# A change to a kernel

A Trainium2 kernel in raw Bass. Each change is traced through the code before it is run; then its result is given, and at the end why.

## The inputs

From the reference program:

~~~python
D_MODEL = 2048
BATCH = 1
SEQ = 256
DEPTH = 1
MEM_LEN = 256
MIX_W = D_MODEL
LRU_W = MIX_W // 4
LRU_BLOCKS = 4
LRU_CONV = 4
LRU_C = 8.0
ML_W = 3 * MIX_W // 8
ML_HEADS = 4
ML_DH = ML_W // ML_HEADS
ML_QKV_BLOCK = 4
ML_CONV = 4
ML_CHUNK = 128
MO_W = MIX_W - LRU_W - ML_W
MO_HEADS = 6
MO_DH = MO_W // MO_HEADS
MOBA_BLOCK = 256
MOBA_TOPK = 3
MOBA_Q_CHUNK = 16
XA_HEADS = 4
XA_DH = 128
XA_W = XA_HEADS * XA_DH
RMS_EPS = 1e-6
LN_EPS = 1e-5
NEG_INF = -1e30
SPLIT_SIZES = (LRU_W, LRU_W, ML_W, ML_W, ML_W, ML_HEADS, ML_HEADS, MO_W, MO_W, MO_W, MO_W)
IN_COLS = sum(SPLIT_SIZES)
SPLIT_POINTS = tuple(int(v) for v in np.cumsum(SPLIT_SIZES)[:-1])
DEPTH_2 = 2
GRID_W = 64
CTX_LEN = 256
N_MIXERS = 2
N_POOL_LAYERS = (DEPTH_2 + N_MIXERS - 1) // N_MIXERS
N_MLA_LAYERS = DEPTH_2 // N_MIXERS
POOL_WIDTH = D_MODEL
POOL_GROUPS = 4
POOL_GROUP_DIM = POOL_WIDTH // POOL_GROUPS
POOL_WINDOWS = (2, 4, 8, 16)
MLA_HEADS = 16
Q_LORA_RANK = 512
KV_LORA_RANK = 512
Q_BLOCK = 128
def setup_inputs(seed=0):
    out = dict(first_inputs(seed))
    for name, value in second_inputs(seed + 1).items():
        if name != "x":
            out[name + "_2"] = value
    return out
def setup_inputs(seed=0):
    import zlib
    import numpy as np
    out = dict(_drawn_inputs(seed))
    spreads = {}
    factors = {'mix_norm_g': 2.87,
     'lru_ba': 8.0,
     'lru_bx': 8.0,
     'ml_conv_b': 5.031,
     'ml_bi': 64.0,
     'ml_norm_g': 7.864,
     'xa_norm_g': 8.0,
     'mem_norm_g': 8.0,
     'ada_b_2': 3.274,
     'pool_b_grp_2': 8.0,
     'mla_q_norm_2': 3.429}
    for name, (base, spread) in spreads.items():
        noise = np.random.default_rng([zlib.crc32(name.encode()), seed]).standard_normal(out[name].shape)
        drawn = base * np.exp(spread * noise) if base else spread * noise
        out[name] = jnp.asarray(drawn.astype(out[name].dtype))
    for name, factor in factors.items():
        out[name] = (out[name] * factor).astype(out[name].dtype)
    return out
~~~

## The kernel

This version passes the check below. Parts that the changes do not touch are left out, as marked.

~~~python
from contextlib import ExitStack
import numpy as np
import concourse.bass as bass
from concourse import mybir
F32 = mybir.dt.float32
F32R = mybir.dt.float32r
ACT = mybir.ActivationFunctionType
ALU = mybir.AluOpType
AX = mybir.AxisListType
P = 128
T = 256
D = 2048
KD = D // P
GW = 512
KC = 4
RMS_EPS = 1e-6
LN_EPS = 1e-5
NEG = -1e30
class Product:
    def __init__(self, name, w, chunks, groups, tiles, seqs, kind, k_groups=1, stride=GW, width=None, pack=None,
                 half=0, src="xs", dest=None, col0=0, korder=None, banks=8, first=None):
        self.name, self.w = name, w
        self.chunks = chunks
        self.groups = groups
        self.tiles = tiles
        self.seqs = seqs
        self.kind = kind
        self.stride = stride
        self.width = width or tiles * P
        self.pack = pack
        self.half = half
        self.src = src
        self.dest = dest
        self.col0 = col0
        self.korder = korder or list(range(chunks))
        self.banks = banks
        self.first = first
        self.primed = 0
        self.two_sums = kind == "sum1"
RINGS = {8: [0, 1, 2, 3, 5, 6, 7], 5: [0, 1, 2, 3, 7], 6: [0, 1, 2, 3, 6, 7], 4: [0, 1, 2, 3]}
def plan(steps):
    chunk = tile = turn = 0
    banks = 8
    count = {"dve": 0, "act": 0}
    last = {}
    for p in steps:
        p.chunk0, p.tile0 = chunk, tile
        p.freed = "act" if p.kind in ("copy1", "copy2", "grp", "gain1", "gain2") else "dve"
        p.free0 = count[p.freed]
        chunk += p.chunks * p.groups
        tile += (p.tiles - 1) * p.groups
        p.bank, p.bank_wait = {}, {}
        if p.banks != banks:
            turn, banks = 0, p.banks
        if p.first is not None:
            turn = p.first
        for i in range(p.groups):
            for n in range(p.tiles):
                if p.banks == 2:
                    bank = 2 * (i % 2) + n // 2
                    count[p.freed] += 1
                    p.bank[i, n], p.bank_wait[i, n] = bank, None if n % 2 else last.get(bank)
                    if n % 2:
                        last[bank] = (p.freed, count[p.freed])
                    continue
                bank = 2 * (i % 2) + n if p.kind == "token" else n if p.banks == 4 else RINGS[p.banks][turn % len(RINGS[p.banks])]
                turn += 1
                count[p.freed] += 1
                p.bank[i, n], p.bank_wait[i, n] = bank, last.get(bank)
                last[bank] = (p.freed, count[p.freed])
    return chunk
def vectors(a):
    v = lambda ap: ap.rearrange("(k p) -> k p", p=P)
    m = lambda ap: ap.rearrange("j (k p) -> (j k) p", p=P)
    return [
        ("mem_g", v(a["mem_norm_g"][0]), 16), ("mix_g", v(a["mix_norm_g"][0]), 16),
        ("c", v(a["c_2"][0]), 16), ("c_ctx", v(a["c_ctx_2"]), 16),
        ("lru_conv_w", m(a["lru_conv_w"][0]), 16), ("xa_g", v(a["xa_norm_g"][0]), 16),
        ("final_g", v(a["final_norm_g"]), 16), ("pre0", v(a["pre_norm_2"][0]), 16),
        ("ada_b0", v(a["ada_b_2"][0]), 48), ("ada_b1", v(a["ada_b_2"][1]), 48),
        ("pre1", v(a["pre_norm_2"][1]), 16), ("post0", v(a["post_norm_2"][0]), 16),
        ("post1", v(a["post_norm_2"][1]), 16),
# ... lines 83 to 100 left out
        self.sem, self.order, self.done = sem, {key: n + 1 for n, key in enumerate(order)}, 0
        self.chain = None
    def inc(self, ins, *key):
        self.done += 1
        assert self.order[key] == self.done, (key, self.order[key], self.done)
        ins.then_inc(self.sem, 1)
        if self.chain:
            self.chain.wait_ge(self.sem, self.done)
    def wait(self, eng, *key):
        eng.wait_ge(self.sem, self.order[key])
def build(nc, a, out):
    w_in, w_out = a["w_in"][0], a["w_out"][0]
    wq, wkv, wo = a["xa_wq"][0], a["xa_wkv"][0], a["xa_wo"][0]
    pw_in, pw_out = a["pool_w_in_2"][0], a["pool_w_out_2"][0]
    mw_in, mw_out, mw_uq, mw_ukv = a["mla_w_in_2"][0], a["mla_w_out_2"][0], a["mla_w_uq_2"][0], a["mla_w_ukv_2"][0]
    kv = Product("kv", wkv, 4, 2, 4, 1, "copy1", half=1, dest=XAK, banks=5)
    win_a = Product("win_a", w_in, 4, 6, 4, 1, "sum1", dest=LX)
    win_b = Product("win_b", w_in, 4, 1, 3, 1, "sum1", dest=LX + 24, col0=6 * GW)
    win_c = Product("win_c", w_in, 4, 6, 4, 1, "copy1", dest=MIXED, col0=3336, banks=4)
# ... lines 120 to 126 stand in the diff
    po = Product("po", pw_out, 4, 4, 4, 2, "gain2", src="mixed", dest=("y", 0), korder=[3, 2, 1, 0], banks=6)
    ckv = Product("ckv", mw_in, 4, 1, 4, 2, "copy2", dest=("y", 4), col0=GW, banks=6)
    kr = Product("kr", mw_in, 4, 1, 1, 2, "copy2", dest=("kr", 0), col0=2 * GW, width=64, pack="twice", banks=6)
    cq = Product("cq", mw_in, 4, 1, 4, 1, "latent1", dest=[32, 34, 36, 38], korder=[3, 2, 1, 0], banks=6)
    GATES = [48 + 2 * k for k in range(8)] + [49 + 2 * k for k in range(8)]
    mg01 = Product("mg01", mw_in, 4, 2, 4, 1, "gate1", dest=GATES[0:8], col0=1088, korder=[3, 2, 1, 0], banks=6)
    mg2 = Product("mg2", mw_in, 4, 1, 4, 1, "gate1", dest=GATES[8:12], col0=1088 + 2 * GW, banks=6)
    mg3 = Product("mg3", mw_in, 4, 1, 4, 1, "gate1", dest=GATES[12:16], col0=1088 + 3 * GW, banks=6, first=2)
    Q_SETS = [[44, 45, 46], [71, 72, 73]]
    KV_SETS = [[32, 34, 36, 38], [40, 67, 42, 69]]
    uq = [Product(f"uq{j}", mw_uq, 1, 1, 3, 1, "copy1", half=1, width=384, pack="heads", col0=384 * j, dest=Q_SETS[j % 2], banks=4)
          for j in range(8)]
    ukv = [Product(f"ukv{j}", mw_ukv, 1, 1, 4, 2, "copy2", src="ps", col0=GW * j, dest=KV_SETS[j % 2], banks=4) for j in range(8)]
    mo = Product("mo", mw_out, 4, 4, 2, 1, "token", width=GW, banks=4)
    pool_chain = [pu[3], pu[2], pg[3], pu[1], pg[2], pu[0], pg[1], pgate[3], pg[0], pgate[2], pgate[1], pgate[0], po]
    products = [kv, win_a, win_b, win_c, mixa, mixo, xq, xo] + pool_chain + [cq, mg01, mg2, ckv, kr, mg3]
    for j in range(8):
        products += [uq[j], ukv[j]]
    products += [mo]
# ... lines 146 to 149 left out
    SPARSE = {kv: {(0, 2): 1, (0, 3): 1, (1, 0): 1, (1, 1): 1},
# ... lines 151 to 153 left out
              xq: {(0, 1): 2, (0, 3): 2}, xo: {(1, 0): 2, (3, 0): 2}}
# ... lines 155 to 166 left out
    with ctx:
# ... lines 168 to 180 left out
        PS = sb("operand_small", [P, KC, 2, 2 * T], F32R)
        XSF = nc.alloc_sbuf_tensor_at("scratch", [P, KD, 2, 2 * T], F32, offset=XS_AT)
        PSF = nc.alloc_sbuf_tensor_at("scratch_small", [P, KC, 2, 2 * T], F32, offset=PS_AT)
        RAW = sb("raw", [P, 2, KC, GW])
        HI = sb("w_high", [P, 2, KC, GW], F32R)
        LO = sb("w_low", [P, 2, KC, GW], F32R)
# ... lines 187 to 210 left out
        PB = [ctx.enter_context(nc.psum_tensor(f"bank{i}", [P, 512], F32)) for i in range(8)]
        raw_ready = [[sem(f"raw_ready{n}{h}") for h in range(2)] for n in range(2)]
        hi_ready, lo_ready, chunk_done, tile_done = sem("hi_ready"), sem("lo_ready"), sem("chunk_done"), sem("tile_done")
        dve_freed, act_freed = sem("bank_freed_dve"), sem("bank_freed_act")
# ... lines 215 to 232 left out
        def sp_chunk(sp, p, i, j):
            c = p.chunk0 + p.chunks * i + j
            slot = c % 2
            cols = slice(p.col0 + p.stride * i, p.col0 + p.stride * i + p.width)
            for h in range(2):
                if c >= 2:
                    sp.wait_ge(lo_ready, 2 * (c - 2) + h + 1)
                row = (p.korder[j] * KC + 2 * h) * P
                src = p.w[row:row + 2 * P, cols].rearrange("(k p) n -> p k n", p=P)
                sp.dma_start(RAW[:, slot, 2 * h:2 * h + 2, 0:p.width], src).then_inc(raw_ready[slot][h], 16)
# ... lines 243 to 249 left out
        def sp_unit(sp, u):
# ... lines 251 to 256 left out
            src = a["ada_w_2"][layer, 2 * part * P:2 * (part + 1) * P, GW * m:GW * (m + 1)]
            sp.dma_start(ARAW[:, us], src.rearrange("(k p) n -> p k n", p=P)).then_inc(ada_loaded[us], 16)
# ... lines 259 to 272 left out
        def act_high(act, p, i, j):
            c = p.chunk0 + p.chunks * i + j
            slot = c % 2
            for h in range(2):
                act.wait_ge(raw_ready[slot][h], 16 * (c // 2 + 1))
                if c >= 2:
                    act.wait_ge(chunk_done, 2 * (c - 2) + h + 1)
# ... lines 280 to 283 left out
        def dve_low(dve, p, i, j):
            c = p.chunk0 + p.chunks * i + j
            slot = c % 2
            for h in range(2):
# ... lines 288 to 292 left out
                ins.then_inc(lo_ready, 1)
        def wait_tile(eng, p, i, n):
            if n < p.tiles - 1:
                eng.wait_ge(tile_done, p.tile0 + n + 1 + (p.tiles - 1) * i)
            else:
                eng.wait_ge(chunk_done, 2 * (p.chunk0 + p.chunks + p.chunks * i))
        def dest_ap(p, i, n):
            if isinstance(p.dest, list):
                if p.seqs == 1:
                    return tile(p.dest[p.tiles * i + n])
                return BIG[:, p.dest[n]:p.dest[n] + 2, :].rearrange("p a t -> p (a t)")
            if isinstance(p.dest, tuple):
                where, t0 = p.dest
# ... lines 306 to 310 left out
                if isinstance(i, int):
                    base += 2 * p.tiles * i
                    return BIG[:, base:base + 2, :].rearrange("p a t -> p (a t)")
                return BIG[:, bass.ds(base + 2 * p.tiles * i, 2), :].rearrange("p a t -> p (a t)")
            base = p.dest + n
            if isinstance(i, int):
                return BIG[:, base + p.tiles * i, :]
            return BIG[:, bass.ds(base + p.tiles * i, 1), :].rearrange("p a t -> p (a t)")
        def act_evac(act, p, i, only=None):
            for n in range(p.tiles) if only is None else [only]:
# ... lines 321 to 323 left out
                elif p.kind == "copy2":
                    wait_tile(act, p, i, n)
                    src = PB[p.bank[i, n]][:, :]
                    d = dest_ap(p, i, n)
                    if p.dest[0] == "pool_u":
                        if p.dest[1] < 3:
                            act.wait_ge(split_lo, splits[f"pp{p.dest[1] + 1}"] + n + 1)
                        src = src.rearrange("p (s t) -> p s t", s=2)
                        d = d[:, :, 8:8 + T]
                    nc.scalar.activation(d, src, ACT.Copy).then_inc(act_freed, 1)
                elif p.kind == "grp":
                    wait_tile(act, p, i, n)
                    k = p.dest[1] + n
# ... lines 337 to 354 left out
                elif p.kind == "gate2":
                    wait_tile(act, p, i, n)
                    if p is pgate[2]:
                        act.wait_ge(split_lo, splits["pp0"] + 4)
# ... lines 359 to 361 left out
        def dve_evac(dve, p, i, only=None):
            for n in range(p.tiles) if only is None else [only]:
# ... lines 364 to 368 left out
                if p.kind == "gate1":
                    dve.wait_ge(gate_ready, p.gate0 + p.tiles * i + n + 1)
                    nc.vector.tensor_tensor(d, d, PB[p.bank[i, n]][:, 0:T], ALU.mult).then_inc(dve_freed, 1)
                elif p.kind == "add1":
                    wait_tile(dve, p, i, n | 1 if p.banks == 2 else n)
# ... lines 374 to 451 left out
        def turned(turn):
            return PB[TURN_BANK[turn]][:, 0:96].rearrange("p (n v m) -> p v m n", n=4, v=2)
        def act_rows(act, turn):
            if turn == 0:
                act.wait_ge(strips_done, (FIRST_ROWS - STRIP0) // 2)
            act.wait_ge(ada_summed, sums_before((STRIP0 // 8 + 1, 12, 20)[turn]))
            rows_ = ROW_COUNT[turn]
            nc.scalar.activation(ROWS[turn][0:rows_, :], PB[4][0:rows_, :], ACT.Copy).then_inc(rows_moved, 1)
# ... lines 460 to 464 left out
        def pool_gate_rows(pool):
            pool.wait_ge(chunk_done, 2 * (mg3.chunk0 + mg3.chunks))
# ... lines 467 to 477 left out
        def pe_rows(pe, turn):
            pe.wait_ge(rows_moved, turn + 1)
            rows_ = ROW_COUNT[turn]
            pick = SUM4[:, :] if turn < 2 else ident[0:rows_, 0:24]
            for n in range(4):
                ins = pe.matmul(PB[TURN_BANK[turn]][:, 24 * n:24 * n + 24], ROWS[turn][0:rows_, n * P:(n + 1) * P], pick,
                                start=True, stop=True, skip_group_check=True)
            ins.then_inc(rows_turned, 1)
        def own_half(p, bank, n):
            at = T * (n % 2) if p.banks == 2 else 0
            return bank[:, at:at + T]
        def pe_block(pe, p, i, j, n, k):
            slot = (p.chunk0 + p.chunks * i + j) % 2
            bank = PB[p.bank[i, n]]
            kk = p.korder[j] * KC + k
            hi, lo = HI[:, slot, k, n * P:(n + 1) * P], LO[:, slot, k, n * P:(n + 1) * P]
            first, last = j == 0 and k == 0, j == p.chunks - 1 and k == KC - 1
            if p.seqs == 1:
                x, out_ = (XS if p.src == "xs" else PS)[:, kk, :, p.half * T:(p.half + 1) * T], own_half(p, bank, n)
                first = first and not (p.banks == 2 and n % 2)
            elif p.src == "mixed":
                x, out_ = PS[:, kk - 12] if kk >= 12 else XS[:, kk], bank[:, :]
            else:
                x, out_ = (XS if p.src == "xs" else PS)[:, kk], bank[:, :]
            if p is cq:
                x, out_ = XS[:, kk, :, 0:T + 2], bank[:, 0:T + 2]
            if p.two_sums:
                pe.matmul(bank[:, :].rearrange("p (s t) -> p s t", s=2), hi, x, start=first, stop=False, skip_group_check=True)
            else:
                pe.matmul(out_, hi, x[:, 0, :], start=first, stop=False, skip_group_check=True)
                pe.matmul(out_, hi, x[:, 1, :], start=False, stop=False, skip_group_check=True)
            return pe.matmul(out_, lo, x[:, 0, :], start=False, stop=last, skip_group_check=True)
        def pe_bank(pe, p, i, n):
            if p.bank_wait[i, n]:
                pe.wait_ge(freed[p.bank_wait[i, n][0]], p.bank_wait[i, n][1])
        def pe_chunk(pe, p, i, j, slab=None):
            c = p.chunk0 + p.chunks * i + j
            for h in range(2):
                pe.wait_ge(lo_ready, 2 * c + h + 1)
                for n in range(p.tiles):
                    if j == 0 and h == 0:
                        pe_bank(pe, p, i, n)
                    for k in (2 * h, 2 * h + 1):
                        ins = pe_block(pe, p, i, j, n, k)
                    if n == p.tiles - 1:
                        ins.then_inc(chunk_done, 1)
                    elif h == 1 and j == p.chunks - 1:
                        ins.then_inc(tile_done, 1)
            if slab is not None:
                pe_modulation(pe, slab)
        def pe_modulation(pe, u):
            if in_strips(u):
                pe_strips(pe, u)
            else:
                pe_ada(pe, u // 8)
        def pe_half(pe, p, j, seq, tiles, last):
            c = p.chunk0 + j
            for h in range(2):
                pe.wait_ge(lo_ready, 2 * c + h + 1)
                for n in tiles:
                    if seq and h == 0:
                        pe_bank(pe, p, 0, n)
                    for k in (2 * h, 2 * h + 1):
                        slot, kk = c % 2, p.korder[j] * KC + k
# ... lines 542 to 546 left out
                if last and n == p.tiles - 1:
                    ins.then_inc(chunk_done, 1)
        def pe_tile(pe, p, n):
            if n == 0:
                pe.wait_ge(lo_ready, 2 * p.chunk0 + 1)
            pe_bank(pe, p, 0, n)
            for k in range(KC):
                if n == 0 and k == 2:
                    pe.wait_ge(lo_ready, 2 * p.chunk0 + 2)
                ins = pe_block(pe, p, 0, 0, n, k)
            if n == p.tiles - 1:
                ins.then_inc(chunk_done, 2)
            else:
                ins.then_inc(tile_done, 1)
        rs = gates = 0
        for p in products:
            if p.kind == "gate2":
                p.steps0, p.gate0 = rs, gates
                rs += p.tiles * p.groups
                gates += p.tiles
            elif p.kind == "gate1":
                p.gate0 = gates
                gates += p.tiles * p.groups
        def slab_after(p, i, j):
            done = [u for u in UNITS[p.name, i, j] if (u % 2 == 0 if in_strips(u) else u % 8 == 7 or u == STRIP0 - 1)]
            return done[0] if done else None
# ... lines 573 to 584 left out
        PRIMED = {"front": [win_c], "cross": [xo]}
        for ps in PRIMED.values():
            for p in ps:
# ... lines 588 to 614 left out
        def pe_product(pe, p, ready=None):
            for i in range(p.groups):
                for j in range(p.chunks):
                    if i == 0 and ready:
                        ready(pe, j)
                    pe_chunk(pe, p, i, j, slab_after(p, i, j))
        TOKT = {0: 32, 1: 48, 2: 48}
        XDEST = {0: CT0, 1: 0, 2: CT0}
        TURNED_BANK = {0: [5, 6], 1: [5, 6], 2: [6, 7]}
        def tok(q):
            return BIG[:, TOKT[q]:TOKT[q] + 16, :].rearrange("p (a k) t -> p a (k t)", a=2)
        def sp_turn(sp, q, src):
            for part in range(4):
                cols = slice(512 * part, 512 * (part + 1))
                sp.dma_start(tok(q)[:, :, cols], src[:, cols].rearrange("(a p) f -> p a f", p=P)).then_inc(tok_in[q][part], 16)
        def pe_turn(pe, q, kk):
            n, banks = 8 * q + kk, TURNED_BANK[q]
            pe.wait_ge(tok_in[q][kk // 2], 16)
            if n >= len(banks):
                pe.wait_ge(tr_free, n - len(banks) + 1)
            for s in range(4):
                k, h = 2 * kk + s // 2, s % 2
                ins = pe.transpose(PB[banks[kk % len(banks)]][:, s * P:(s + 1) * P], tok(q)[:, h, k * P:(k + 1) * P], ident[:, :])
            ins.then_inc(tr_done, 1)
        def act_turn(act, q, kk):
            banks = TURNED_BANK[q]
            act.wait_ge(tr_done, 8 * q + kk + 1)
            d = BIG[:, XDEST[q] + 2 * kk:XDEST[q] + 2 * kk + 2, :].rearrange("p k t -> p (k t)")
            nc.scalar.activation(d, PB[banks[kk % len(banks)]][:, :], ACT.Copy).then_inc(tr_free, 1)
        def src_tiles(n, k, count=1):
            t0, st = n["src"]
# ... lines 646 to 650 left out
        def act_norm_high(act, n, first=0, last=None):
            for k in range(first, n["nk"] if last is None else last):
# ... lines 653 to 657 left out
        def dve_operand(dve, n, first, last):
# ... lines 659 to 665 left out
            for k in range(first, last):
# ... lines 667 to 670 left out
                if k > first:
                    low(k - 1)
            low(last - 1)
        xs_dst = lambda half: (lambda k, part: XS[:, k, part, half * T:(half + 1) * T])
        ps_dst = lambda half: (lambda k, part: PS[:, k, part, half * T:(half + 1) * T])
        vcol = lambda name: (lambda k: V[name][:, k:k + 1])
        mod = lambda r: (lambda k: MODS[:, r, k:k + 1])
        norms = {
            "pre0c": dict(src=(CT0, 1), nk=16, gain=mod(1), shift=mod(3), dst=xs_dst(1), work=56),
            "pre0": dict(src=(0, 1), nk=16, gain=mod(0), shift=mod(2), dst=xs_dst(0)),
            "pre1": dict(src=(0, 1), nk=16, gain=lambda k: mod(0)(k ^ 12), shift=lambda k: mod(2)(k ^ 12),
                         dst=lambda k, part: xs_dst(0)(k ^ 12, part), at=lambda k: k ^ 12),
            "pre1c": dict(src=(CT0, 1), nk=16, gain=mod(1), shift=mod(3), dst=xs_dst(1)),
            "ckv": dict(src=(40, 2), nk=4, gain=vcol("kv_g"), shift=None, dst=ps_dst(0)),
            "ckvc": dict(src=(41, 2), nk=4, gain=vcol("kv_g"), shift=None, dst=ps_dst(1)),
            "cq": dict(src=(32, 2), nk=4, gain=vcol("q_g"), shift=None, dst=xs_dst(1)),
# ... lines 687 to 698 left out
        def load_vectors(eng, part):
            setup.wait(eng, "rows")
            for name, src, n in VEC[0:12] if part == 0 else VEC[12:24]:
                b, r = place[name] // P, place[name] % P
                eng.dma_start(VROW[r:r + n, b * P:(b + 1) * P], src).then_inc(vec_in[part], 16)
# ... lines 704 to 721 left out
        HFX = [BIG[:, 72:76, :], BIG[:, 68:72, :]]
        four_of = lambda t0, q: BIG[:, t0 + 4 * q:t0 + 4 * q + 4, :]
        operand_of = lambda half, q, part: XS[:, 4 * q:4 * q + 4, part, half * T:(half + 1) * T]
        def pe_front(pe):
# ... lines 726 to 745 left out
            for i in range(2):
                for j in range(4):
                    if i == 0:
                        front_dve.wait(pe, "lm", j)
                    pe_chunk(pe, kv, i, j, slab_after(kv, i, j))
# ... lines 751 to 827 left out
        def dve_front(dve):
# ... lines 829 to 848 left out
            def low(key, q):
                front_act.wait(dve, "h" + key, q)
                x, half = (four_of(CT0, q), 1) if key == "m" else (HFX[q % 2], 0)
                st.inc(v.tensor_sub(operand_of(half, q, 1), x, operand_of(half, q, 0).bitcast(F32)), "l" + key, q)
# ... lines 853 to 946 left out
        def dve_conv(dve, st, first, src, dst, w, key):
            first.wait(dve, "c3", key)
            for j in (2, 1, 0):
# ... lines 950 to 952 left out
                st.inc(nc.vector.scalar_tensor_tensor(dst[:, s:T], src[:, 0:T - s], w(j), dst[:, s:T], ALU.mult, ALU.add),
# ... lines 954 to 1013 left out
        split_hi, split_lo = sem("split_high"), sem("split_low")
        splits = {}
        order = [("ml", 6), ("lru", 4), ("mo", 6), ("xo", 4), ("pp3", 4), ("pp2", 4), ("pp1", 4), ("pp0", 4), ("py3", 4), ("py2", 4), ("py1", 4), ("py0", 4)]
        n0 = 0
        for name, n in order:
            splits[name] = n0
            n0 += n
        def act_split(act, name, k, src, dst):
            nc.scalar.activation(dst, src, ACT.Copy).then_inc(split_hi, 1)
        def dve_split(dve, name, k, src, dst, hi):
            dve.wait_ge(split_hi, splits[name] + k + 1)
            nc.vector.tensor_sub(dst, src, hi.bitcast(F32)).then_inc(split_lo, 1)
# ... lines 1026 to 1475 left out
        def pe_middle(pe):
            for c in range(24):
                i, j = divmod(c, 4)
                pe_chunk(pe, win_c, i, j, slab_after(win_c, i, j))
                pe_beside(pe, c)
            pe.wait_ge(split_lo, splits["lru"] + 4)
            for c in range(8):
                i, j = divmod(c, 2)
                pe_chunk(pe, mixa, i, j, slab_after(mixa, i, j))
# ... lines 1485 to 1517 left out
            c = 2 ** int(np.floor(np.log2(n)))
            return pow2(c) + pow2(2 * c)[0::2][:n - c]
        DIST = SMALL[:, 0:2 * T].rearrange("p (q k) -> p q k", q=2)
        dist_in = sem("distances_in")
        scale_o = float(P) ** -0.5
        AST = small[:, 46:56]
        HEADS = 4
        cr_pe = steps("cross_pe", [("v", 0), ("v", 1)] + [("s", h) for h in range(4)]
                      + [("t", 0), ("t", 1), ("o", 0), ("t", 2), ("o", 1), ("t", 3), ("o", 2), ("o", 3)])
        cr_act = steps("cross_act", [("v", 0), ("v", 1), ("e", 0, 0), ("e", 0, 1), ("e", 1, 0), ("e", 1, 1), ("pt", 0),
                                     ("e", 2, 0), ("e", 2, 1), ("pt", 1), ("e", 3, 0), ("e", 3, 1), ("pt", 2), ("pt", 3)])
        cr_dve = steps("cross_dve", [("mx", 0), ("nm", 0), ("mx", 1), ("nm", 1)]
                       + [x for h in range(4) for x in [("rs", h), ("nr", h, 0), ("nr", h, 1)]
                          + ([("mx", h + 2), ("nm", h + 2)] if h < 2 else [])])
        exp_table = sem("exp_table")
        cr_q, cr_k, cr_v = (lambda h: tile(40 + h)), (lambda h: tile(XAK + h)), (lambda h: tile(XAV + h))
        cr_two = lambda n: BIG[:, XAV + 2 * n:XAV + 2 * n + 2, :].rearrange("p a t -> p (a t)")
        cr_stat = lambda h: AST[:, 4 * (h % 2):4 * (h % 2) + 4]
        CL = lambda h: BIG[:, 66 + 2 * (h % 2):68 + 2 * (h % 2), :]
# ... lines 1537 to 1543 stand in the diff
                cr_act.wait(pe, "v", n - 1)
            for m in range(4):
                ins = pe.transpose(PB[7][:, m * P:(m + 1) * P], cr_v(2 * n + m // 2)[:, (m % 2) * P:(m % 2 + 1) * P], ident[:, :])
            cr_pe.inc(ins, "v", n)
# ... lines 1548 to 1553 stand in the diff
                if h >= 2:
                    cr_act.wait(pe, "pt", h - 2)
                for kt in range(2):
                    for qt in range(2):
                        ins = pe.transpose(cr_turned(h)[:, kt * T + qt * P:kt * T + (qt + 1) * P],
                                           CL(h)[:, qt, kt * P:(kt + 1) * P], ident[:, :])
# ... lines 1560 to 1567 stand in the diff
                cr_pe.inc(ins, "o", h)
            for h in range(HEADS):
                pe.wait_ge(dve_freed, xq.free0 + h + 1)
                for qt in range(2):
                    ins = pe.matmul(cr_scores(h)[:, qt * T:(qt + 1) * T], cr_q(h)[:, qt * P:(qt + 1) * P], cr_k(h),
                                    start=True, stop=True, skip_group_check=True)
# ... lines 1574 to 1583 stand in the diff
                m = cr_stat(h)
                cr_dve.wait(act, "nm", h)
                if h >= 2:
                    cr_pe.wait(act, "t", h - 2)
                for qt in range(2):
                    cr_act.inc(s(CL(h)[:, qt, :], cr_scores(h)[:, qt * T:(qt + 1) * T], ACT.Exp, bias=m[:, qt:qt + 1], scale=scale_o,
                                 accum_out=m[:, 2 + qt:3 + qt]), "e", h, qt)
            def turned(h):
                cr_pe.wait(act, "t", h)
                if h >= 2:
                    cr_pe.wait(act, "o", h - 2)
                cr_act.inc(s(CP(h).rearrange("p a t -> p (a t)"), cr_turned(h)[:, :], ACT.Copy), "pt", h)
            def high(h):
                cr_pe.wait(act, "o", h)
                act_split(act, "xo", h, cr_out(h)[:, 0:T], cr_operand(h, 0))
            s(small[:, 63:64], EPS, ACT.Exp).then_inc(exp_table, 1)
            prime(act, "cross", act_high)
            exponentials(0)
            exponentials(1)
# ... lines 1603 to 1612 left out
        def dve_cross(dve):
# ... lines 1614 to 1625 left out
            def low(h):
                dve_split(dve, "xo", h, cr_out(h)[:, 0:T], cr_operand(h, 1), cr_operand(h, 0))
# ... lines 1628 to 1654 left out
        def pe_moba(pe, c):
# ... lines 1656 to 1680 left out
            def output(h):
                mb_act.wait(pe, "pt", h)
                if h:
                    mb_dve.wait(pe, "o", h - 1)
                else:
                    mb_act.wait(pe, "v", 2)
                for kt in range(2):
                    ins = pe.matmul(PB[7][:, 0:T], tile(MV[h])[:, kt * P:(kt + 1) * P], MP(h)[:, kt, :],
                                    start=kt == 0, stop=kt == 1)
                mb_pe.inc(ins, "o", h)
# ... lines 1691 to 1700 left out
            elif c < 6:
                scores(c)
                turn_probs(c - 1)
                output(c - 2)
            elif c == 6:
                turn_probs(5)
                output(4)
            else:
                output(5)
# ... lines 1710 to 1750 left out
        def dve_moba(dve, c):
# ... lines 1752 to 1766 left out
            def output(h):
                mb_pe.wait(dve, "o", h)
                st.inc(v.tensor_tensor(tile(MZ[h]), PB[7][:, 0:T], tile(MZ[h]), ALU.mult), "o", h)
# ... lines 1770 to 1774 left out
            elif c < 7:
# ... lines 1776 to 1778 left out
                if c >= 3:
                    output(c - 3)
                probs(c - 1)
            elif c == 7:
                output(4)
            else:
                for h in range(4):
                    dve_split(dve, "mo", h, tile(MZ[h]), mo_operand(h, 1), mo_operand(h, 0))
                output(5)
# ... lines 1788 to 1792 left out
        def dve_mods(dve, l, turn):
            v = nc.vector
            dve.wait_ge(rows_turned, turn + 1)
            four_cols = lambda ap: ap.rearrange("p (b n) -> p b n", n=4)
            for w in range(2):
                v.tensor_tensor(four_cols(MODS[:, 2 + w, :]), turned(turn)[:, w, 0:4, :], four_cols(V[f"ada_b{l}"][:, 0:16]), ALU.add).then_inc(md, 1)
                v.tensor_tensor(four_cols(MODS[:, w, :]), turned(turn)[:, w, 4:8, :], four_cols(V[f"ada_b{l}"][:, 16:32]), ALU.add).then_inc(md, 1)
# ... lines 1800 to 1810 left out
        def dve_gates(dve, l, turn):
            v = nc.vector
            dve.wait_ge(rows_turned, turn + 1)
            four_cols = lambda ap: ap.rearrange("p (b n) -> p b n", n=4)
            for w in range(2):
                v.tensor_tensor(four_cols(MODS[:, 4 + w, :]), turned(turn)[:, w, 8:12, :], four_cols(V[f"ada_b{l}"][:, 32:48]), ALU.add).then_inc(md, 1)
# ... lines 1817 to 1829 left out
        def pe_mixo(pe):
# ... lines 1831 to 1841 left out
            for c in range(8):
                i, j = divmod(c, 2)
                if c < 2:
                    pe.wait_ge(split_lo, splits["mo"] + (2, 6)[c])
                pe_chunk(pe, mixo, i, j, slab_after(mixo, i, j))
# ... lines 1847 to 1854 left out
            for j in range(4):
                mix_dve.wait(pe, "l", 4 * j + 3)
                pe_chunk(pe, xq, 0, j, slab_after(xq, 0, j))
# ... lines 1858 to 1864 left out
        def act_mixo(act):
# ... lines 1866 to 1874 left out
            act.wait_ge(split_lo, splits["mo"] + 6)
# ... lines 1876 to 1891 left out
            for j in range(4):
                act_high(act, xq, 0, j)
# ... lines 1894 to 1898 left out
                if j == 1:
                    act.wait_ge(chunk_done, 2 * (mixo.chunk0 + 8))
# ... lines 1901 to 1909 left out
        def dve_mixo(dve):
# ... lines 1911 to 1926 left out
            for j in range(4):
                dve_low(dve, xq, 0, j)
# ... lines 1929 to 1931 left out
                if j == 1:
                    ctx_act.wait(dve, "r")
                    ctx_dve.inc(v.reciprocal(RXC, RXC), "r")
                    dve_mods(dve, 0, 0)
                    dve_final_gains(dve)
                if j:
                    ctx_dve.wait(dve, "r")
                    dve.wait_ge(md, MODS0)
                    dve_operand(dve, norms["pre0c"], 4 * j - 4, 4 * j)
            root_act.wait(dve, "r")
            ctx_dve.inc(v.reciprocal(RST[:, :], RST[:, :]), "rx")
            ctx_dve.wait(dve, "rx")
            dve_evac(dve, xq, 0)
        xo_act = steps("xo_act_steps", [("s", k) for k in range(16)] + [("r",)] + [("x", q) for q in range(4)] + [("r1",)])
        xo_pe = steps("xo_pe", [("s", i) for i in range(4)] + [("r1",)])
        xo_dve = steps("xo_dve_steps", [("r",)] + [("x", q) for q in range(1, 4)] + [("r1",)] + [("x1", k) for k in range(16)])
        def pe_xo(pe):
            def sums(i):
                for n in range(4):
# ... lines 1951 to 1959 stand in the diff
            pe_half(pe, pu[3], 0, 1, (0, 1), False)
            sums(3)
            pe_half(pe, pu[3], 0, 1, (2, 3), False)
            pe.wait_ge(xs_ready, norms["pre0"]["xs0"] + 4)
            pe_half(pe, pu[3], 0, 0, (0, 1, 2, 3), True)
            pe_pools(pe)
        def act_xo(act):
            def squares(i):
                for n in range(4):
                    k = 4 * i + n
                    act.wait_ge(dve_freed, xo.free0 + k + 1)
                    if n == 0 and i:
                        xo_pe.wait(act, "s", i - 1)
                    xo_act.inc(nc.scalar.activation(SQM[n], tile(k), ACT.Square, scale=GFS[:, k:k + 1]), "s", k)
            nc.scalar.activation(small[:, 63:64], EPS, ACT.Sqrt).then_inc(root_table, 1)
            for i in range(4):
                if unprimed(xo, i, 0):
                    act_high(act, xo, i, 0)
# ... lines 1978 to 1988 left out
        def dve_xo(dve):
            for i in range(4):
                if unprimed(xo, i, 0):
                    dve_low(dve, xo, i, 0)
                if i == 1:
                    dve_operand(dve, norms["pre0c"], 12, 16)
                if i:
                    dve_evac(dve, xo, i - 1)
                dve_ada(dve, xo, i, 0)
            dve_low(dve, pu[3], 0, 0)
            dve_evac(dve, xo, 3)
# ... lines 2000 to 2005 left out
        PADW = T + 16
        UPAD = flat[:, 64 * T:64 * T + 4 * 2 * PADW].rearrange("p (n s t) -> p n s t", n=4, s=2)
        p0 = 64 * T + 8 * PADW
        TA = [flat[:, p0 + m * 2 * PADW:p0 + (m + 1) * 2 * PADW].rearrange("p (s t) -> p s t", s=2) for m in range(2)]
# ... lines 2010 to 2023 left out
        def dve_pool(dve, g, n):
# ... lines 2025 to 2030 left out
            src, width = UPAD[:, n], PADW
            for d in range(g + 1):
# ... lines 2033 to 2035 left out
                st.inc(v.tensor_tensor(TA[d % 2][:, :, 0:width], src[:, :, 0:width], src[:, :, 2 ** d:2 ** d + width], ALU.add),
                       f"a{d}", g, n)
                src = TA[d % 2]
            st.wait(dve, f"a{g}", g, n)
            mean = src[:, :, 8 - left:8 - left + T]
# ... lines 2041 to 2053 left out
        def act_pooled(act, g, n):
            pool_dve.wait(act, "p", g, n)
            if g < 3:
                act.wait_ge(chunk_done, 2 * (pg[g + 1].chunk0 + 1))
# ... lines 2058 to 2064 left out
        def act_gated(act, q):
            last = pg[0] if q == 3 else pgate[0]
            act.wait_ge(chunk_done, 2 * (last.chunk0 + last.chunks))
# ... lines 2068 to 2187 left out
        def pe_pools(pe):
            for p in pool_chain:
                ready = None
                if p in pg:
                    ready = lambda e, j, g=pg.index(p): e.wait_ge(split_lo, splits[f"pp{g}"] + 4)
                if p is po:
                    ready = lambda e, j: e.wait_ge(split_lo, splits[f"py{po.korder[j]}"] + 4)
# ... lines 2195 to 2198 left out
                if p is pu[3]:
                    for j in range(1, 4):
                        ready(pe, j)
                        pe_chunk(pe, p, 0, j, slab_after(p, 0, j))
                elif p is po:
                    for i in range(3):
                        for j in range(4):
                            if i == 0:
                                ready(pe, j)
                            pe_chunk(pe, p, i, j, slab_after(p, i, j))
# ... lines 2209 to 2234 left out
        def pe_po_half(pe, j, h, seqs):
            c = po.chunk0 + 4 * 3 + j
            pe.wait_ge(lo_ready, 2 * c + h + 1)
            for n in range(4):
                for k in (2 * h, 2 * h + 1):
                    slot, kk = c % 2, po.korder[j] * KC + k
                    hi, lo = HI[:, slot, k, n * P:(n + 1) * P], LO[:, slot, k, n * P:(n + 1) * P]
                    x = PS[:, kk - 12] if kk >= 12 else XS[:, kk]
                    for seq in seqs:
                        first = (j, k) == (0, 0) and n % 2 == 0
                        if first:
                            pe_bank(pe, po, 3, 2 * seq + n // 2)
                        for part in range(2):
                            pe.matmul(po_region(seq, n), hi, x[:, part, seq * T:(seq + 1) * T], start=first and part == 0,
# ... lines 2249 to 2254 left out
                if (j, h) == (3, 1) and seqs == (1,) and n < 3:
                    ins.then_inc(tile_done, 1)
            if seqs != (0,):
                ins.then_inc(chunk_done, 1)
# ... lines 2259 to 2280 left out
        def act_shift_columns(act, k0, k1):
            out_, shift = shift_of(k0, k1, 0)
            act.wait_ge(md, MODS1)
            act.wait_ge(chunk_done, 2 * (po.chunk0 + (14 if k0 >= 8 else 16)))
# ... lines 2285 to 2314 left out
        def act_latents(act):
# ... lines 2316 to 2336 left out
            for j in range(4):
                act.wait_ge(chunk_done, 2 * (cq.chunk0 + j + 1))
# ... lines 2339 to 2478 left out
        def pe_latents(pe):
            xs = lambda n, k: pe.wait_ge(xs_ready, norms[n]["xs0"] + k)
            def sums(bank, src, c0=0):
                for k in range(4):
                    ins = pe.matmul(PB[bank][:, c0:c0 + T], ones[:, :], BIG[:, src + k, :], start=k == 0, stop=k == 3,
# ... lines 2484 to 2496 left out
            for j in range(4):
# ... lines 2498 to 2501 left out
                pe_chunk(pe, cq, 0, j)
# ... lines 2503 to 2506 left out
            for i in range(2):
                for j in range(4):
                    if i == 0:
                        xs("pre1", 4 * j + 4)
                    pe_chunk(pe, mg01, i, j)
# ... lines 2512 to 2516 left out
            for j in range(4):
                pe_chunk(pe, mg2, 0, j)
# ... lines 2519 to 2522 left out
            for j in range(4):
                xs("pre1c", 4 * j + 4)
                pe_chunk(pe, ckv, 0, j)
            for j in range(4):
                pe_chunk(pe, kr, 0, j)
# ... lines 2528 to 2531 left out
            for j in range(4):
                pe_chunk(pe, mg3, 0, j)
# ... lines 2534 to 2549 left out
        def order(first, early, late):
            names = list(first)
# ... lines 2552 to 2573 left out
        before = lambda j, u, n: divmod(4 * j + u - n, 4)
        def pe_pairs(pe):
# ... lines 2576 to 2596 left out
            def output(a, u):
                la_act.wait(pe, "pt", a, u)
                b, w = before(a, u, 1)
                if b >= 0:
                    la_dve.wait(pe, "o", b, w)
                for kt in range(4):
                    ins = pe.matmul(PB[4][:, 0:P], VA[u // 2][:, kt, :], PPT[u % 2][:, kt * P:(kt + 1) * P],
                                    start=kt == 0, stop=kt == 3)
                la_pe.inc(ins, "o", a, u)
            for j in range(10):
# ... lines 2607 to 2617 left out
                if j >= 2:
                    output(j - 2, 3)
# ... lines 2620 to 2645 left out
                if att:
                    output(a, 0)
# ... lines 2648 to 2651 left out
                if att:
                    output(a, 1)
# ... lines 2654 to 2656 left out
                if att:
                    output(a, 2)
# ... lines 2659 to 2724 left out
        def dve_pairs(dve):
# ... lines 2726 to 2736 left out
            def output(a, u):
                h, qt = u // 2, u % 2
                la_pe.wait(dve, "o", a, u)
                st.inc(v.tensor_tensor(OT[:, h, qt * P:(qt + 1) * P], PB[4][:, 0:P],
                                       BIG[:, GATES[2 * a + h], qt * P:(qt + 1) * P], ALU.mult), "o", a, u)
            dve_low(dve, ukv[0], 0, 0)
            for j in range(10):
                a = j - 1
                att, on = 0 <= a < 8, j < 8
                if j >= 2:
                    output(j - 2, 3)
# ... lines 2748 to 2781 left out
                if att:
                    probs(a, 1)
                    output(a, 0)
# ... lines 2785 to 2789 left out
                if att:
                    probs(a, 2)
                    output(a, 1)
# ... lines 2793 to 2795 left out
                if att:
                    probs(a, 3)
                    output(a, 2)
# ... lines 2799 to 2825 left out
        def pe_tokens(pe, i, j):
            c = mo.chunk0 + 4 * i + j
            slot, end = c % 2, (i, j) == (3, 3)
            def part(h, n):
                if j == 0 and h == 0:
                    pe_bank(pe, mo, i, n)
# ... lines 2832 to 2834 left out
                for k in (2 * h, 2 * h + 1):
                    x = XS[:, KC * j + k, :, n * P:(n + 1) * P]
# ... lines 2837 to 2841 left out
            if end:
                for n in range(2):
                    for h in range(2):
                        pe.wait_ge(lo_ready, 2 * c + h + 1)
                        ins = part(h, n)
                    if n:
                        ins.then_inc(chunk_done, 2)
                    else:
                        ins.then_inc(tile_done, 1)
                return
            for h in range(2):
                pe.wait_ge(lo_ready, 2 * c + h + 1)
                ins = part(h, 0)
                if h == 1 and j == 3:
                    ins.then_inc(tile_done, 1)
                part(h, 1).then_inc(chunk_done, 1)
# ... lines 2858 to 2924 left out
        STAGES = ["front", "middle", "mixo", "cross", "xo", "latents",
                  "pairs", "mo"]
        def run(eng, me, stage_fn):
            for name in STAGES:
                stage_fn[name](eng)
                if name not in ("middle", "mixo","cross", "xo", "latents", "pairs", "mo"):
                    stage_end(eng, me)
        @block.sync
        def _(sp):
            sp_front(sp)
            sp_product(sp, win_c)
            for p in [mixa, mixo, xq, xo] + pool_chain + [cq, mg01, mg2, ckv, kr, mg3]:
# ... lines 2937 to 2948 left out
        def _(act):
# ... lines 2950 to 2952 left out
            stages_ = dict(front=act_front, middle=act_middle, mixo=act_mixo,
                           cross=act_cross, xo=act_xo, latents=act_latents, pairs=act_pairs, mo=act_mo)
            run(act, "act", stages_)
        @block.vector
        def _(dve):
# ... lines 2958 to 2960 left out
            stages_ = dict(front=dve_front, middle=dve_middle,
                           mixo=dve_mixo, cross=dve_cross, xo=dve_xo, latents=dve_latents, pairs=dve_pairs,
# ... lines 2963 to 2965 left out
        def _(pe):
            stages_ = dict(front=pe_front, middle=pe_middle, mixo=pe_mixo,
                           cross=pe_cross, xo=pe_xo, latents=pe_latents, pairs=pe_pairs, mo=pe_mo)
# ... lines 2969 to 3007 left out
~~~

## The check

Each version is built for the chip and then run in the instruction-level simulator with its race detector on. The run must end, and the outputs must be finite and agree with the reference within bounds. A version can fail by a data race, a semaphore race, a deadlock, NaN or inf, wrong values, a read of memory that it has not written, or a refusal by the build. The simulator fills memory that was never written with NaN and refuses most reads of bytes that still belong to an earlier tile.

## Change 1, to the kernel above

~~~diff
--- before.py
+++ after.py
@@ -120,7 +120,7 @@
     mixa = Product("mixa", w_out, 2, 4, 4, 1, "add1", half=1, dest=0, korder=[0, 1], banks=2)
     mixo = Product("mixo", w_out, 2, 4, 4, 1, "add1", half=1, dest=0, korder=[2, 3], banks=2)
     xq = Product("xq", wq, 4, 1, 4, 1, "root1", dest=40, banks=5)
-    xo = Product("xo", wo, 1, 4, 4, 1, "add1", src="ps", dest=0, banks=6)
+    xo = Product("xo", wo, 1, 4, 4, 1, "add1", src="ps", dest=0, banks=2)
     pu = [Product(f"pu{g}", pw_in, 4, 1, 4, 2, "copy2", dest=("pool_u", g), col0=g * GW, banks=6) for g in range(4)]
     pg = [Product(f"pg{g}", a["pool_w_grp_2"][0][g], 1, 1, 4, 2, "grp", src="ps", dest=("y", 4 * g), banks=6) for g in range(4)]
     pgate = [Product(f"pgate{g}", pw_in, 4, 1, 4, 2, "gate2", dest=("y", 4 * g), col0=D + g * GW, banks=6) for g in range(4)]
@@ -1537,7 +1537,7 @@
         CP = lambda h: BIG[:, 70 + 2 * (h % 2):72 + 2 * (h % 2), :]
         cr_scores = lambda h: PB[xq.bank[0, h]]
         cr_turned = lambda h: PB[6 + h % 2]
-        cr_out = lambda h: PB[5] if h % 2 == 0 else PB[xq.bank[0, 0]]
+        cr_out = lambda h: PB[5]
         cr_operand = lambda h, part: PS[:, h, part, 0:T]
         def pe_cross_values(pe, n):
             if n:
@@ -1548,6 +1548,17 @@
         def act_cross_values(act, n):
             cr_pe.wait(act, "v", n)
             cr_act.inc(nc.scalar.activation(cr_two(n), PB[7][:, :], ACT.Copy), "v", n)
+        def pe_xo_head(pe, h):
+            pe.wait_ge(split_lo, splits["xo"] + h + 1)
+            pe.wait_ge(lo_ready, 2 * xo.chunk0 + h // 2 + 1)
+            for n in range(xo.tiles):
+                if h == 0:
+                    pe_bank(pe, xo, 0, n)
+                ins = pe_block(pe, xo, 0, 0, n, h)
+                if h == KC - 1 and n < xo.tiles - 1:
+                    ins.then_inc(tile_done, 1)
+            if h % 2:
+                ins.then_inc(chunk_done, 1)
         def pe_cross(pe):
             def turn(h):
                 cr_dve.wait(pe, "nr", h, 1)
@@ -1560,8 +1571,8 @@
                 cr_pe.inc(ins, "t", h)
             def output(h):
                 cr_act.wait(pe, "pt", h)
-                if h >= 2:
-                    pe.wait_ge(split_lo, splits["xo"] + h - 1)
+                if h:
+                    pe.wait_ge(split_lo, splits["xo"] + h)
                 for kt in range(2):
                     ins = pe.matmul(cr_out(h)[:, 0:T], cr_v(h)[:, kt * P:(kt + 1) * P], CP(h)[:, kt, :],
                                     start=kt == 0, stop=kt == 1)
@@ -1574,10 +1585,17 @@
                 cr_pe.inc(ins, "s", h)
             cr_act.wait(pe, "v", 1)
             turn(0)
-            for h in range(HEADS):
-                if h + 1 < HEADS:
-                    turn(h + 1)
-                output(h)
+            turn(1)
+            output(0)
+            turn(2)
+            output(1)
+            pe_xo_head(pe, 0)
+            turn(3)
+            output(2)
+            pe_xo_head(pe, 1)
+            output(3)
+            pe_xo_head(pe, 2)
+            pe_xo_head(pe, 3)
         def act_cross(act):
             s = nc.scalar.activation
             def exponentials(h):
@@ -1951,9 +1969,11 @@
                     xo_act.wait(pe, "s", 4 * i + n)
                     ins = pe.matmul(PB[5][:, 0:T], ones[:, :], SQM[n], start=i == 0 and n == 0, stop=i == 3 and n == 3)
                 xo_pe.inc(ins, "s", i)
-            pe.wait_ge(split_lo, splits["xo"] + 4)
             for i in range(4):
-                pe_chunk(pe, xo, i, 0, slab_after(xo, i, 0))
+                if i:
+                    pe_chunk(pe, xo, i, 0, slab_after(xo, i, 0))
+                elif slab_after(xo, 0, 0) is not None:
+                    pe_modulation(pe, slab_after(xo, 0, 0))
                 if i:
                     sums(i - 1)
             pe.wait_ge(xs_ready, norms["pre0c"]["xs0"] + 4)
~~~

### Trace

1. Hunks in order.
 - `xo` goes from `banks=6` to `banks=2`. This alters its PSUM banks, `bank_wait` and the ring turn of later products.
 - `cr_out` becomes `PB[5]` for every head. `xq.bank[0, 0]` is no longer an output bank.
 - `pe_xo_head` is new. It reads HI, LO and PS, writes the banks of xo group 0, and touches `split_lo`, `lo_ready`, `tile_done` and `chunk_done`.
 - `output(h)` waits on `split_lo` from h = 1, at `splits["xo"] + h`.
 - The PE order in cross becomes t0, t1, o0, t2, o1, H0, t3, o2, H1, o3, H2, H3.
 - `pe_xo` drops its `split_lo` wait and group 0's chunk, and keeps a branch for group 0's modulation slab.

2. Bank plan.
 - xq has `banks=5` after a 2-bank product, so `turn` restarts and xq takes banks 0, 1, 2, 3. `cr_scores(h)` is PB[h].
 - For xo, `bank = 2 * (i % 2) + n // 2`. Group 0 uses banks 0,0,1,1; group 1 uses 2,2,3,3; group 2 uses 0 and 1 again; group 3 uses 2 and 3.
 - Even n carries `last.get(bank)` and odd n carries None. `pe_bank` skips None.
 - Group 0's waits name xq's evacuations. Group 2's bank 0 wait names the count after group 0's n = 1.

3. Does H0 overwrite live scores? The planned waits cover xq's evacuation, not the later scores in PB[0] and PB[1].
 - H0 comes after turn(0) and turn(1), which run `cr_dve.wait(pe, "nr", h, 1)` for heads 0 and 1.
 - On DVE, `mx` 0 and 1 come earlier in the `cr_dve` order. The normalization is listed after `rs`, which uses the sums that `accum_out` of the Exp leaves. Its own waits are left out.
 - Scores 2 and 3, possibly still being read, lie in banks 2 and 3, which H0 to H3 do not touch. Group 1 writes banks 2 and 3 only after turn(3).
 - The printed `nr` waits close this as far as the order lists show.

4. Accumulation in a shared bank.
 - H0, n = 0: `first` is true, start clears bank 0's bits, and columns 0:256 are written by `own_half`.
 - H0, n = 1: `first = first and not (p.banks == 2 and n % 2)` gives False. Columns 256:512 find clear bits and overwrite.
 - n = 2 and n = 3 repeat this in bank 1.
 - H1 to H3 have k ≠ 0, so no start, and they add. The two halves use disjoint columns with one start per bank, which is the idiom the Trainium skill gives on its PSUM page for two groups sharing a bank. PE matmuls also complete in order.

5. Counts.
 - H0 and H1 wait for `lo_ready` 2·chunk0+1, H2 and H3 for 2·chunk0+2. These match halves k = 0,1 and k = 2,3.
 - `chunk_done` rises once at h = 1 and once at h = 3. Three `tile_done` increments come at h = 3 for n = 0, 1, 2. `pe_chunk` gives the same totals, and PE is their only incrementer in these lines.
 - The add evacuation waits on `n | 1`: tile 1 for the first pair, `chunk_done` for the second. DVE therefore does not read a bank before both halves are complete.

6. Operands of the heads. `pe_block(pe, xo, 0, 0, n, h)` has kk = h and reads PS[:, h, :, 0:T]. `act_split` writes part 0 and `dve_split` writes part 1 after the `split_hi` wait. `split_lo >= splits["xo"] + h + 1` covers both. HI and LO of the chunk stay protected because their refill waits on `chunk_done`. No operand is read before it is written.

7. PB[5] reuse. Before o1, PE waits for one xo split, which means low(0) is done and high(0) before it. o2 waits for two and o3 for three. Then `sums(0)` in `pe_xo` starts PB[5] again. The removed wait for four splits is met by H3's wait for `+ 3 + 1`, earlier on the same queue.

8. Can the new waits form a cycle? On PE, o1 now needs high(0) and low(0).
 - Both need o0, which is earlier. On ACT, pt0, e2, pt1, e3 and pt2 need at most t2 and o0 from PE, all before o1. Only pt3 waits for t3, which now follows o1.
 - A cycle would need high(0) queued behind `turned(3)`. The placement of the high calls is left out, so this is not settled in print.
 - o2 needs low(1), which needs o1. o3 needs low(2), which needs o2. H1 and H2 need nothing stronger than the o2 and o3 waits.
 - On DVE, nr3 needs e3, which does not depend on o1, so low(0) on either side of nr3 is harmless.

9. Is the weight low part early enough? H0 now blocks on `lo_ready` of xo chunk 0 before t3.
 - ACT runs `prime(act, "cross", act_high)` before its exponentials, and `PRIMED` names xo.
 - DVE's position for the primed `dve_low` is left out. A low part placed after low(2) would hang, but no printed line puts it there.

10. Groups 1 to 3 in `pe_xo`. Group 2 needs evac(0), which DVE performs at i = 1. Group 3 needs evac(1), performed at i = 2. `dve_low` at i = 2 needs `act_high` of chunk 2, which needs chunk 0's `chunk_done`, already given by H1 and H3. No cycle arises. `SPARSE` gives xo units only at (1, 0) and (3, 0), so group 0 has no slab, and its branch issues nothing.

11. Ring shift after xo. pu[3] formerly started at turn 16 (index 4, bank 6). Now the width changes from 2 to 6, so it starts at index 0.
 - Its tiles use banks 0 to 3. Banks 0 and 1 wait for group 2's evacuation, banks 2 and 3 for group 3's. DVE reaches evac(3) after `dve_low(dve, pu[3], 0, 0)`, which does not need pu[3]'s matmuls.
 - cq starts at index 4 (banks 6,7,0,1), ckv takes 2,3,6,7 and kr bank 0. mg3 keeps 2,3,6,7 by `first=2`, and now waits on ckv's four copies.
 - All of these waits come from `plan`. Fixed banks in those stages (`TURN_BANK`, the latent sums' arguments) are left out, and collisions with them are not visible. PB[4] and PB[5] stay outside the 6-ring.
 - cross's turned banks 6 and 7 are last read by pt2 and pt3, which o2 and o3 wait for.

12. Weighing. No printed line produces a fault. The riskiest new access is H0's write of banks 0 and 1 over old scores, closed by `cr_dve.wait(pe, "nr", h, 1)` in turn(0) and turn(1). The remaining exposure is a hang from the unseen ACT or DVE order, or a clash with a fixed bank after the ring shift. The forecast is a pass.

Verdict before the run: it passes the check (chance of passing: 66 in 100).

### Result

The version passed the check. It also gave the right result on a Trainium2 chip.

## Why change 1 passed

A near version failed with a data race:

~~~text
PsumBankConflict: PSUM bank conflict (core 0): PE WRITE(bank3) and the earlier Activation READ(bank3) both use PSUM bank 3, partitions 0-31, and nothing orders them: the earlier instruction is Activation instruction #509 and engine PE is only synchronized with Activation instructions through #507.
Prior Instruction I-2491 : ACT Activation wait:S[cross_act]>=11 out=[dt.float32@big_set+17664:[[19968, 128], [1, 256]], dt.float32@small_set+53:[[64, 128], [1, 1]]] in=[dt.float32@bank3_set+256:[[512, 128], [1, 256]], dt.float32@small_set+51:[[64, 128], [1, 1]], 0.08838834764831845, 0] func=ActivationFunctionType.Exp  update:S[cross_act]++1
[cut]
~~~

From that version to this one:

~~~diff
--- before.py
+++ after.py
@@ -19,5 +19,5 @@
 class Product:
     def __init__(self, name, w, chunks, groups, tiles, seqs, kind, k_groups=1, stride=GW, width=None, pack=None,
-                 half=0, src="xs", dest=None, col0=0, korder=None, banks=8, odd_first=0, first=None):
+                 half=0, src="xs", dest=None, col0=0, korder=None, banks=8, first=None):
         self.name, self.w = name, w
         self.chunks = chunks
@@ -35,5 +35,4 @@
         self.korder = korder or list(range(chunks))
         self.banks = banks
-        self.odd_first = odd_first
         self.first = first
         self.primed = 0
@@ -59,5 +58,5 @@
             for n in range(p.tiles):
                 if p.banks == 2:
-                    bank = 2 * ((i + p.odd_first) % 2) + n // 2
+                    bank = 2 * (i % 2) + n // 2
                     count[p.freed] += 1
                     p.bank[i, n], p.bank_wait[i, n] = bank, None if n % 2 else last.get(bank)
@@ -122,5 +121,5 @@
     mixo = Product("mixo", w_out, 2, 4, 4, 1, "add1", half=1, dest=0, korder=[2, 3], banks=2)
     xq = Product("xq", wq, 4, 1, 4, 1, "root1", dest=40, banks=5)
-    xo = Product("xo", wo, 1, 4, 4, 1, "add1", src="ps", dest=0, banks=2, odd_first=1)
+    xo = Product("xo", wo, 1, 4, 4, 1, "add1", src="ps", dest=0, banks=2)
     pu = [Product(f"pu{g}", pw_in, 4, 1, 4, 2, "copy2", dest=("pool_u", g), col0=g * GW, banks=6) for g in range(4)]
     pg = [Product(f"pg{g}", a["pool_w_grp_2"][0][g], 1, 1, 4, 2, "grp", src="ps", dest=("y", 4 * g), banks=6) for g in range(4)]
~~~

The easiest break is `pe_xo_head(pe, 0)`: it runs before `turn(3)`, while scores of head 3 may still be read. `bank_wait` covers only the evacuations of `xq`. With `bank = 2 * (i % 2) + n // 2`, group 0 writes banks 0 and 1, the scores of heads 0 and 1.

Those reads are finished. `output(0)` runs `cr_act.wait(pe, "pt", 0)`, value 7 in the `cr_act` order, after all four Exps of heads 0 and 1 (values 3 to 6). `turn(1)` waits for `nr` of head 1, listed after `mx` 0 and `mx` 1. Group 1 writes banks 2 and 3 after `turn(3)` and `output(3)`, whose `pt` 3 wait is value 14.

The near version set `odd_first=1`, so group 0 went to banks 2 and 3. Its named ACT read of bank 3 is an Exp behind `cross_act` >= 11, so it makes value 12: `("e", 3, 1)`. On `cross_act` the PE had by H0 waited only up to `pt` 1, value 10. The PE instruction is not named; likely it is H0's n = 2, the first write of bank 3.

The rule, from the message and the PSUM page: two engines' accesses to one bank and quadrant must be ordered.

The trace in hindsight. Steps 2 and 3 decided it: group 0 gets banks 0 and 1, and heads 2 and 3 stay in banks 2 and 3. Step 3 leans on `nr`, whose own waits are left out; the printed `cr_act.wait(pe, "pt", 0)` closes the Exp reads directly. Its "possibly still being read" is false of head 2 at H0: `output(1)` has by then waited for `pt` 1, value 10, after that head's Exps at values 8 and 9.

Step 8 is false in the "now" of "t3, which now follows o1": the removed loop also ran `turn(3)` at h = 2, after `output(1)`. Only H0 between them is new. Its "H1 and H2 need nothing stronger" holds for `split_lo` alone: H2 also waits for the second `lo_ready` half, as step 5 says.

Steps 8, 9 and 11 left open the place of `high(0)`, the primed `dve_low`, and fixed banks after the ring shift. The pass settles these for the simulator, and the chip's right result agrees. The ring recount holds: 64 turns bring `cq` to index 4.

To carry over. When a product's matmuls are moved ahead of the last score reads, list the banks its first group gets from the plan and check that each earlier reader of those banks is behind a wait PE has already passed; the planned `bank_wait` does not count the scores.
